# A change to a kernel

A Trainium2 kernel in raw Bass. Each change is traced through the code before it is run; then its result is given, and at the end why.

## The inputs

From the reference program:

~~~python
D_MODEL = 1024
BATCH = 1
SEQ = 1024
DEPTH = 2
DEC_BATCH = 8
DEC_SEQ = 8
PAST_LEN = 1024
PAGE_SIZE = 128
N_MIXERS = 2
N_A = (DEPTH + 1) // 2
N_B = DEPTH // 2
RW_HEAD = 64
RW_HEADS = D_MODEL // RW_HEAD
RW_DECAY_LORA = 64
RW_AAA_LORA = 64
RW_GATE_LORA = 160
RW_GN_EPS = 64e-5
ATT_GROUPS = ((128, 1), (512, 4), (2048, 16))
N_GROUPS = 3
ATT_HEADS = 8
ATT_HEAD_DIM = 64
ATT_WIDTH = ATT_HEADS * ATT_HEAD_DIM
ATT_SCALE = ATT_HEAD_DIM ** -0.5
ROT_DIM = ATT_HEAD_DIM // 4
ROPE_THETA = 500000.0
D_FF = 2816
CONV_W = 3
NORM_EPS = 1e-6
F32 = jnp.float32
kernel_name = 'hybrid_rwkv7_dilated_swa_convffn_step'
_drawn_inputs = setup_inputs
def setup_inputs(seed: int = 0) -> dict:
    key = jax.random.key(seed)
    ks = iter(jax.random.split(key, 64))
    nrm = lambda shape, scale=1.0: jax.random.normal(next(ks), shape, F32) * scale
    D = D_MODEL
    H, N = RW_HEADS, RW_HEAD
    F2 = 2 * D_FF
    wl = [min(w, PAST_LEN) for (w, _) in ATT_GROUPS]
    kvshape = lambda L: (N_B, DEC_BATCH, L, 2, ATT_HEADS, ATT_HEAD_DIM)
    return {
        'x_prompt': nrm((BATCH, SEQ, D)),
        'x_sample': nrm((DEC_BATCH, DEC_SEQ, D)),
        'state_shift': nrm((N_A, DEC_BATCH, D)),
        'state_wkv': nrm((N_A, DEC_BATCH, H, N, N), 0.3),
        'cache_kv_w128': nrm(kvshape(wl[0])),
        'cache_kv_w512': nrm(kvshape(wl[1])),
        'cache_kv_w2048': nrm(kvshape(wl[2])),
        'state_conv': nrm((DEPTH, DEC_BATCH, CONV_W - 1, F2)),
        'norm_g': 1.0 + nrm((DEPTH, 4, D), 0.05),
        'rw_mu': jax.random.uniform(next(ks), (N_A, 6, D), F32),
        'rw_wr': nrm((N_A, D, D), D ** -0.5),
        'rw_wk': nrm((N_A, D, D), D ** -0.5),
        'rw_wv': nrm((N_A, D, D), D ** -0.5),
        'rw_wo': nrm((N_A, D, D), D ** -0.5),
        'rw_w0': nrm((N_A, D), 0.5),
        'rw_w1': nrm((N_A, D, RW_DECAY_LORA), D ** -0.5),
        'rw_w2': nrm((N_A, RW_DECAY_LORA, D), 0.3 * RW_DECAY_LORA ** -0.5),
        'rw_a0': nrm((N_A, D), 0.5),
        'rw_a1': nrm((N_A, D, RW_AAA_LORA), D ** -0.5),
        'rw_a2': nrm((N_A, RW_AAA_LORA, D), 0.3 * RW_AAA_LORA ** -0.5),
        'rw_g1': nrm((N_A, D, RW_GATE_LORA), D ** -0.5),
        'rw_g2': nrm((N_A, RW_GATE_LORA, D), RW_GATE_LORA ** -0.5),
        'rw_kk': 0.85 + nrm((N_A, D), 0.05),
        'rw_ka': 1.0 + nrm((N_A, D), 0.05),
        'rw_rk': nrm((N_A, H, N), 0.1),
        'rw_lnx_g': 1.0 + nrm((N_A, D), 0.05),
        'rw_lnx_b': nrm((N_A, D), 0.02),
        'at_wqkv': nrm((N_B, D, 3 * N_GROUPS * ATT_WIDTH), D ** -0.5),
        'at_wo': nrm((N_B, ATT_WIDTH, D), ATT_WIDTH ** -0.5),
        'ff_wup': nrm((DEPTH, D, F2), D ** -0.5),
        'ff_conv_w': nrm((DEPTH, CONV_W, F2), CONV_W ** -0.5),
        'ff_conv_b': nrm((DEPTH, F2), 0.02),
        'ff_wdown': nrm((DEPTH, D_FF, D), D_FF ** -0.5),
    }
def setup_inputs(seed=0):
    import zlib
    import numpy as np
    out = dict(_drawn_inputs(seed))
    spreads = {}
    factors = {}
    for name, (base, spread) in spreads.items():
        noise = np.random.default_rng([zlib.crc32(name.encode()), seed]).standard_normal(out[name].shape)
        drawn = base * np.exp(spread * noise) if base else spread * noise
        out[name] = __import__('jax').numpy.asarray(drawn.astype(out[name].dtype))
    for name, factor in factors.items():
        out[name] = (out[name] * factor).astype(out[name].dtype)
    return out
~~~

## The kernel

This version passes the check below. Parts that the changes do not touch are left out, as marked.

~~~python
from contextlib import ExitStack
import numpy as np
import concourse.bass as bass
from concourse import mybir
F32 = mybir.dt.float32
ACT = mybir.ActivationFunctionType
ALU = mybir.AluOpType
AX = mybir.AxisListType
D, SEQ, NB, NS = 1024, 1024, 8, 8
P = 128
KT = D // P
T = SEQ + NB * NS
DFF = 2816
FT = DFF // P
PAIRS, HD, C = D // 128, 64, 64
NCH = T // C
# ... lines 17 to 37 left out
        self.ps = ctx.enter_context(nc.psum_tensor("ps", [P, 8, 512], F32))
# ... lines 39 to 98 left out
def tail(m, a, layer, src, kt, weights, mixed, reload=None):
    nc = m.nc
    PADW = SEQ + 2 + NB * (NS + 2)
# ... lines 102 to 110 left out
    with ExitStack() as ctx:
        sem = lambda n: ctx.enter_context(nc.semaphore(f"t{layer}_{n}"))
# ... lines 113 to 281 left out
        def _(act):
# ... lines 283 to 325 left out
            for n, (f, q, b) in enumerate(ups):
# ... lines 327 to 342 left out
                else:
                    act.activation(row[:, 2 + t0:2 + SEQ], ps[:, 0:SEQ - t0], ACT.Copy)
                    act.activation(pview(row)[:, :, 2:2 + NS], ps[:, SEQ - t0:w].rearrange("p (b s) -> p b s", b=NB),
# ... lines 346 to 356 left out
        def _(dve):
# ... lines 358 to 412 left out
            for f in range(FT):
# ... lines 414 to 418 left out
                for q, dst in enumerate((gate, cval)):
# ... lines 420 to 423 left out
                    dve.tensor_copy(keep[:, 2:18].rearrange("p (b s) -> p b s", b=NB),
                                    pview(row)[:, :, NS:NS + 2]).then_inc(kept, 1)
                    cw = lambda j: vec[:, s, 4 * q + j:4 * q + j + 1]
                    parts = ((dst[:, 0:SEQ], lambda j: row[:, j:j + SEQ]), (sview(dst), lambda j: pview(row)[:, :, j:j + NS]))
# ... lines 428 to 452 left out
def rwkv_inputs(m, a, scratch):
# ... lines 454 to 456 left out
    NU = 3 * PAIRS
    with ExitStack() as ctx:
        sem = lambda n: ctx.enter_context(nc.semaphore(f"in_{n}"))
# ... lines 460 to 497 left out
        def _(pool):
            pool.tensor_copy(last, m.H[:, :, SEQ - 1:T:NS]).then_inc(kept, 1)
        @block.vector
        def _(dve):
# ... lines 502 to 504 left out
            for k in range(KT):
                hs = m.H[:, k, SEQ:T].rearrange("p (b s) -> p b s", b=NB)
                xs = xx[:, k, SEQ:T].rearrange("p (b s) -> p b s", b=NB)
                dve.tensor_tensor(xs[:, :, 1:NS], hs[:, :, 0:NS - 1], hs[:, :, 1:NS], ALU.subtract)
# ... lines 509 to 518 left out
        def _(pe):
# ... lines 520 to 535 left out
            for j in range(3):
                with pe.Fori(0, PAIRS // 2) as i:
# ... lines 538 to 560 left out
def rwkv_core(m, a, scratch):
    nc = m.nc
    PC = NCH - 1
    SC = NCH - 1
    LAST = PAIRS - 1
    PIPE = [(0, "sa"), (0, "kn"), (0, "bonus"), (1, "sa")]
    for i in range(PAIRS):
# ... lines 568 to 571 left out
        PIPE += ([(i + 1, "bonus")] if i < LAST else []) + [(i, "t4"), (i, "z3"), (i, "x4"), (i, "t5"), (i, "z4"), (i, "y5"),
                                                            (i, "G"), (i, "H"), (i, "E"), (i, "N"), (i, "RP"), (i, "Y")]
        PIPE += ([(i + 2, "sa")] if i + 2 < PAIRS else []) + [(i, "g")]
# ... lines 575 to 579 left out
    for i, st in PIPE:
        for half in range(3 if st == "sa" else 2):
# ... lines 582 to 588 left out
            if st == "Y" and half == 1:
                in_chain = (PAIR[i, "Y", 0], p, recent[0])
# ... lines 591 to 594 left out
            who = "y" if st == "Y" else "a" if st in BY_ACT else "d"
            counts[who] += 1
            TAKEN[u] = (who, counts[who])
            if st != "Y":
# ... lines 599 to 602 left out
    def numbered(first, before, after, end):
        order = list(first)
        for i in range(PAIRS):
# ... lines 606 to 608 left out
    SUMS = numbered([(0, "levels"), (0, "keys")], ["vars"], ([], ["keys"], ["W", "U"]), [(LAST, "vars")])
    ACTS = numbered([(0, "squares"), (0, "roots"), (0, "powers")], ["deviations", "deviation_roots"],
                    (["queries"], ["squares", "roots", "powers"], ["U"]), [(LAST, "deviations"), (LAST, "deviation_roots")])
    with ExitStack() as ctx:
        sem = lambda n: ctx.enter_context(nc.semaphore(f"rw_{n}"))
# ... lines 614 to 616 left out
        full, outd, outa, ylocal, yfull, ytaken, am = (
            sem(n) for n in ("psum_full", "dve_out", "act_out", "y_local", "y_full", "y_out", "level_mask"))
        prep_d, gn_d, acts, small_ps = (sem(n) for n in ("prep_dve", "norm_dve", "act_done", "small_psum"))
# ... lines 620 to 626 left out
        ATc, KQc, RBc, RKc, BTc, KTc, VTc, QTc, BVc, AMc, Yc, Tc = (ch(row(r, n)) for r, n in (
            (m.big, 12), (m.big, 13), (m.big, 14), (m.big, 15), (m.big, 19), (m.big, 20), (m.big, 21),
            (m.w, 0), (m.w, 1), (m.w, 2), (m.w, 3), (m.w, 4)))
        Xc, Gc, Ec, Nc, Hc, Sc = KQc, KQc, ATc, AMc, Tc, QTc
# ... lines 631 to 648 left out
        pv = small(8 * PAIRS).rearrange("p (i n) -> p i n", i=PAIRS)
        pend = [small(PC + NB) for _ in range(2)]
        qm = small(NB * (C + NS))
        sout = small(9 * HD).rearrange("p (n v) -> p n v", n=9)
        sbc = small(NB * HD).rearrange("p (b v) -> p b v", b=NB)
        Ws, Us = small(HD), small(HD)
# ... lines 655 to 688 left out
        def _(sp):
# ... lines 690 to 693 left out
            fetch(Kk, PAIRS, ld_k)
# ... lines 695 to 700 left out
            fetch(V, 2 * PAIRS, ld_v)
            fetch(Rt[1], 1, ld_r[1])
            sp.dma_start(sbc, a["s0c"][0]).then_inc(ld_s, 16)
            wait_full(sp, 0, "sa", 2)
            sp.dma_start(lw, a["lw2"][1, :, 0:2, :]).then_inc(ld_w, 16)
            for i in range(PAIRS):
                if i < LAST:
                    sp.wait_ge(prep_d, prepared(i, "ready"))
                    fetch(Kk, PAIRS + i + 1, ld_k)
# ... lines 710 to 712 left out
                if i + 2 < PAIRS:
# ... lines 714 to 718 left out
                if i:
                    sp.wait_ge(std, (i - 1) * 17 + 17)
                    sp.dma_start(a["o_state"][i - 1], sout).then_inc(out_s, 16)
                    sp.dma_start(sbc, a["s0c"][i]).then_inc(ld_s, 16)
                if i < LAST:
                    wait_full(sp, i, "vt", 1)
                    fetch(V, 2 * PAIRS + i + 1, ld_v)
            sp.wait_ge(std, LAST * 17 + 17)
            sp.dma_start(a["o_state"][LAST], sout).then_inc(out_s, 16)
            sp.wait_ge(out_s, 16 * PAIRS)
        @block.gpsimd
        def _(pool):
            pool.memset(qm, 0.0).then_inc(zeroed, 1)
            pool.wait_ge(consts, 9 * 16)
            for i in range(PAIRS):
                for half, (c0, c1) in enumerate(((0, 8), (8, NCH))):
                    wait_taken(pool, i, "at", half)
                    pool.tensor_tensor(AMc[:, c0:c1, :], ATc[:, c0:c1, :], bc(lm[:, 0, :], c1 - c0), ALU.mult).then_inc(am, 1)
                pool.wait_ge(acts, ACTS[i, "U"])
                pool.tensor_tensor(um, bc(Us, NB), rowb.unsqueeze(2).broadcast_to([P, NB, HD]), ALU.mult)
                pool.tensor_tensor(vm, bc(VTc[:, SC, :], NB), rowb.unsqueeze(2).broadcast_to([P, NB, HD]),
                                   ALU.mult).then_inc(masked, 1)
        @block.scalar
        def _(act):
            def gates(i):
                for g, (t0, n) in enumerate(TB):
                    wait_full(act, i, "sa", g)
                    for q, (dst, bias) in enumerate(((SG, PW0), (A, PA0))):
                        ins = act.activation(dst[:, t0:t0 + n], m.ps[:, 2 * PAIR[i, "sa", g] + q, 0:n], ACT.Sigmoid, bias=col(i, bias))
                    ins.then_inc(outa, 1)
# ... lines 749 to 751 left out
            def squares(j):
                act.wait_ge(prep_d, prepared(j, "q0"))
                act.activation(EP, Qt[j % 2], ACT.Square).then_inc(acts, 1)
            def roots(j):
                act.wait_ge(small_ps, SUMS[j, "keys"])
                act.activation(rootk, m.ps[:, 6, 0:18], ACT.Sqrt).then_inc(acts, 1)
# ... lines 758 to 761 left out
            def inverse_powers(j):
# ... lines 763 to 766 left out
                act.activation(pend[j % 2][:, PC:PC + NB], EP[:, SEQ + NS - 1:T:NS], ACT.Copy).then_inc(acts, 1)
            def out(i, st, dst, scale=1.0):
# ... lines 769 to 772 left out
                act.activation(dst[:, SC, :], sample_psum(i, st), ACT.Copy, scale=scale).then_inc(outa, 1)
            def take_y(i, half):
                act.wait_ge(yfull, 2 * i + half + 1)
                ins = act.activation(octet(ch(YT), half), octet_ps(i, "Y", half), ACT.Copy)
                if half:
                    ins = act.activation(ch(YT)[:, SC, :], sample_psum(i, "Y"), ACT.Copy)
                ins.then_inc(ytaken, 1)
            def deviations(i):
                wait_taken(act, i, "mean", 1)
                act.activation(SQ, YT, ACT.Square).then_inc(acts, 1)
            def deviation_roots(i):
                act.wait_ge(small_ps, SUMS[i, "vars"])
                act.activation(rootv, m.ps[:, 7, 0:18], ACT.Sqrt, bias=m.eps[:, 1:2], scale=1.0 / HD).then_inc(acts, 1)
            act.wait_ge(consts, 9 * 16)
            gates(0)
# ... lines 788 to 792 left out
            gates(1)
            act.wait_ge(zeroed, 1)
            for i in range(PAIRS):
# ... lines 796 to 802 left out
                out(i, "vt", VTc)
                act.wait_ge(prep_d, prepared(i, "ready"))
                dst = qm.rearrange("p (b x) -> p b x", x=C + NS)[:, :, 0:NS]
                act.activation(dst, Qt[i % 2][:, SEQ:T].rearrange("p (b s) -> p b s", b=NB), ACT.Copy).then_inc(acts, 1)
# ... lines 807 to 821 left out
                out(i, "G", Gc, scale=-1.0)
                out(i, "H", Hc)
                act.wait_ge(small_ps, SUMS[i, "U"])
                act.activation(Us, m.ps[:, 7, 0:HD], ACT.Copy, scale=-1.0).then_inc(acts, 1)
                if i + 2 < PAIRS:
                    act.wait_ge(prep_d, prepared(i + 1, "ready"))
                    gates(i + 2)
# ... lines 829 to 837 left out
        def _(dve):
# ... lines 839 to 855 left out
            def inverse_norms(j):
                dve.wait_ge(acts, ACTS[j, "roots"])
# ... lines 858 to 872 left out
            def scale_r(j):
                dve.wait_ge(acts, ACTS[j, "powers"])
# ... lines 875 to 882 left out
            def mask(i, st, which, dst):
                for half in range(2):
                    wait_full(dve, i, st, half)
                    ins = dve.tensor_tensor(octet(dst, half), octet_ps(i, st, half), bc2(ms[:, which, :]), ALU.mult)
                    if half:
                        ins = dve.tensor_tensor(dst[:, SC, :], sample_psum(i, st), ms[:, which + 2, :], ALU.mult)
# ... lines 889 to 893 left out
            def sample_state(i):
                dve.wait_ge(stp, i * 16 + 16)
                dve.tensor_tensor(sout[:, 0:NB, :], m.ps[:, 6, :].rearrange("p (b v) -> p b v", b=NB), sbc, ALU.add)
# ... lines 897 to 899 left out
            def inverse_deviations(i):
                dve.wait_ge(acts, ACTS[i, "deviation_roots"])
# ... lines 902 to 912 left out
            def level(i, l):
                for half in range(2):
                    wait_full(dve, i, f"t{l}", half)
                    ins = dve.tensor_tensor(octet(Tc, half), octet_ps(i, f"t{l}", half), bc2(lt[:, l, :]), ALU.mult)
                    if half:
                        ins = dve.tensor_tensor(Tc[:, SC, :], sample_psum(i, f"t{l}"), lt[:, l, :], ALU.mult)
                    ins.then_inc(outd, 1)
            def update(i, st, dst):
                for half in range(2):
                    wait_full(dve, i, st, half)
                    ins = dve.tensor_tensor(octet(dst, half), octet(dst, half), octet_ps(i, st, half), ALU.subtract)
                    if half:
                        ins = dve.tensor_tensor(dst[:, SC, :], dst[:, SC, :], sample_psum(i, st), ALU.subtract)
                    ins.then_inc(outd, 1)
            def from_one(i, st, dst):
                for half in range(2):
                    wait_full(dve, i, st, half)
                    ins = dve.tensor_tensor(octet(dst, half), bc2(two), octet_ps(i, st, half), ALU.subtract)
                    if half and st == "t0":
                        ins = dve.tensor_tensor(dst[:, SC, :], two, sample_psum(i, st), ALU.subtract)
# ... lines 933 to 948 left out
            for i in range(PAIRS):
# ... lines 950 to 954 left out
                mask(i, "rb", 1, RBc)
                mask(i, "rk", 1, RKc)
# ... lines 957 to 984 left out
                dve.tensor_tensor(Ws, BVc[:, SC, :], m.ps[:, 6, 0:HD], ALU.add).then_inc(sampw, 1)
# ... lines 986 to 1016 left out
        def _(pe):
            def free(i, st, half):
                if BEFORE[i, st, half] is not None:
                    wait_taken(pe, *BEFORE[i, st, half])
            def project(i, st, lhs, rhs):
                for b, (t0, n) in enumerate(TB):
                    if b != 1:
                        free(i, st, b // 2)
                    mm = pe.matmul(block_ps(i, st, b), lhs, rhs[:, t0:t0 + n], start=True, stop=True)
                    if b:
                        mm.then_inc(full, 1)
            def gates(i, g):
                t0, n = TB[g]
                pe.wait_ge(ld_w, 16 * (i + 1))
                free(i, "sa", g)
                p = 2 * PAIR[i, "sa", g]
                for c in heads:
                    for q, r in enumerate(heads):
                        mm = pe.matmul(m.ps[c, p + q, 0:n], lw[r, q, c], lora[r, 0, t0:t0 + n], start=True, stop=True)
                mm.then_inc(full, 1)
            def out_gate(i, b, part):
                t0, n = TB[b]
                if part == 0:
                    pe.wait_ge(ld_g, 16 * (i + 1))
                    if b != 1:
                        free(i, "g", b // 2)
                    pe.matmul(block_ps(i, "g", b), lg[:, 0, :], lora[:, 1, t0:t0 + n], start=True, stop=False)
                else:
                    mm = pe.matmul(block_ps(i, "g", b), lg[0:32, 1, :], lora[0:32, 2, t0:t0 + n], start=False, stop=True)
                    if b:
                        mm.then_inc(full, 1)
            def sums(src, bank_):
                for j in range(9):
                    t0 = min(j * P, T - P)
                    mm = pe.matmul(m.ps[:, bank_, 2 * j:2 * j + 2], src[:, t0:t0 + P], bones[:, 0:P:64], start=True, stop=True)
                mm.then_inc(small_ps, 1)
            def spread(i, st, inv):
                for j in range(9):
                    b = j // 3
                    if j in (0, 6):
                        free(i, st, b // 2)
                    rows = slice(0, P) if j < 8 else slice(64, P)
                    n = P if j < 8 else 64
                    for h, r in enumerate(heads):
                        mm = pe.matmul(m.ps[r, 2 * PAIR[i, st, b // 2] + b % 2, (j % 3) * P:(j % 3) * P + n],
                                       inv[rows, 2 * j + h:2 * j + h + 1].broadcast_to([n, 64]), m.ident[rows, rows],
                                       start=True, stop=True)
                    if j in (5, 8):
                        mm.then_inc(full, 1)
            def key_sums(j):
                pe.wait_ge(acts, ACTS[j, "squares"])
                if j > 1:
                    pe.wait_ge(std, (j - 2) * 17 + 17)
                sums(EP, 6)
            def key_norms(j):
                pe.wait_ge(prep_d, prepared(j, "inv"))
                spread(j, "kn", invk)
            def bonus(j):
                pe.wait_ge(prep_d, prepared(j, "rkr"))
                project(j, "bonus", bones, EI)
            def means(i):
                wait_taken(pe, i, "Y", 1)
                project(i, "mean", mean64, YT)
            def var_sums(i):
                pe.wait_ge(acts, ACTS[i, "deviations"])
                sums(SQ, 7)
            def var_norms(i):
                pe.wait_ge(gn_d, i + 1)
                spread(i, "vn", invv)
            def side(h, c, kind):
                return heads[h ^ (c % 2 if kind == "crossed" else 0)]
            def chunks(i, st, parts, source, target, before=None, last=NCH):
                for half in range(2):
                    free(i, st, half)
                    if before is not None:
                        before(half)
                    for c0 in range(8 * half, min(8 * half + 9, last), 2):
                        for q, (lhs, rhs) in enumerate(parts):
                            for c in range(c0, min(c0 + 2, 8 if half == 0 else last)):
                                for h in range(2):
                                    r, o = side(h, c, source), side(h, c, target)
                                    bank, col0 = place(i, st, c)
                                    mm = pe.matmul(m.ps[o, bank, col0:col0 + C], lhs[r, c, :], rhs[r, c, :] if len(rhs.shape) == 3 else rhs[r],
                                                   start=(q == 0), stop=(q == len(parts) - 1))
                    mm.then_inc(full, 1)
            def y_part(i, c, lhs, rhs, start, stop, source, width=(0, C)):
                bank, col0 = place(i, "Y", c)
                for h in range(2):
                    r, o = side(h, c, source), heads[h]
# ... lines 1106 to 1111 stand in the diff
                    mm = pe.matmul(m.ps[r, 7, l * C:(l + 1) * C], lm[r, l, :], two[r], start=True, stop=True)
            mm.then_inc(small_ps, 1)
            for g in range(3):
                gates(0, g)
            key_sums(0)
            key_norms(0)
            bonus(0)
            for g in range(3):
                gates(1, g)
            for i in range(PAIRS):
                ahead = i + 1 if i < LAST else None
                Qch, Rch = ch(Qt[i % 2]), ch(Rt[i % 2])
                pe.wait_ge(prep_d, prepared(i, "ready"))
                chunks(i, "at", [(Bc, Qch)], "plain", "crossed")
                chunks(i, "kq", [(Kc, Qch)], "plain", "crossed")
                if i:
                    means(i - 1)
                chunks(i, "rb", [(Bc, Rch)], "plain", "crossed")
                chunks(i, "rk", [(Kc, Rch)], "plain", "crossed")
                chunks(i, "bt", [(Bc, two)], "plain", "crossed")
                if i:
                    var_sums(i - 1)
                chunks(i, "kt", [(Kc, two)], "plain", "crossed")
                chunks(i, "vt", [(Vc, two)], "plain", "crossed")
                if i:
                    var_norms(i - 1)
                chunks(i, "qt", [(Qch, two)], "plain", "plain")
                chunks(i, "bv", [(KQc, VTc)], "crossed", "plain",
                       lambda half: (wait_taken(pe, i, "vt", half), wait_taken(pe, i, "kq", half)))
                chunks(i, "t0", [(AMc, two)], "crossed", "crossed", lambda half: pe.wait_ge(am, 2 * i + half + 1))
                if ahead:
                    key_sums(ahead)
                for l in range(1, 6):
                    if l == 3 and ahead:
                        key_norms(ahead)
                    if l == 4 and ahead:
                        bonus(ahead)
                    def ready_t(half):
                        wait_taken(pe, i, f"x{l - 1}" if l > 1 else "t0", half)
                    def ready_x(half):
                        wait_taken(pe, i, f"t{l}", half)
                        wait_taken(pe, i, f"z{l - 1}", half)
                    chunks(i, f"t{l}", [(ATc, Xc)], "crossed", "plain", ready_t)
                    chunks(i, f"z{l - 1}", [(Xc, two)], "crossed", "plain")
                    if l < 5:
                        chunks(i, f"x{l}", [(Yc, Tc)], "plain", "crossed", ready_x)
                    else:
                        chunks(i, "y5", [(Tc, Yc)], "plain", "plain", ready_x)
                pe.wait_ge(acts, ACTS[i, "queries"])
                pe.wait_ge(ld_s, 16 * (i + 1))
                if i:
                    pe.wait_ge(std, (i - 1) * 17 + 17)
                for b in range(NB):
                    for r in heads:
                        mm = pe.matmul(m.ps[r, 6, 0:C], qm[r, b * C:(b + 1) * C], sbc[r, b, :], start=(b == 0), stop=(b == NB - 1))
                mm.then_inc(small_ps, 1)
                chunks(i, "G", [(Yc, BVc)], "plain", "crossed",
                       lambda half: (wait_taken(pe, i, "bv", half), wait_taken(pe, i, "y5", half)))
                chunks(i, "H", [(Yc, QTc)], "plain", "crossed")
                pe.wait_ge(sampw, i + 1)
                for r in heads:
                    mm = pe.matmul(m.ps[r, 7, 0:HD], Yc[r, SC, :], Ws[r], start=True, stop=True)
                mm.then_inc(small_ps, 1)
# ... lines 1175 to 1193 stand in the diff
                    for r in heads:
                        mm = pe.matmul(m.ps[r, 6 + c % 2, 0:HD], Ec[r, c, :], Sc[r, c - 1, :], start=True, stop=True)
                    mm.then_inc(stp, 1)
                    if c == 1:
                        wait_taken(pe, i, "RP", 1)
                    if c in (1, 8):
                        pe.wait_ge(ylocal, 2 * i + (2 if c == 8 else 1))
# ... lines 1201 to 1208 stand in the diff
                pe.wait_ge(masked, i + 1)
                for q, (lhs, rhs) in enumerate(((BTc, um), (KTc, vm))):
                    for r in heads:
                        mm = pe.matmul(m.ps[r, 6, :], lhs[r, SC, :], rhs[r].rearrange("p b v -> p (b v)"), start=(q == 0), stop=(q == 1))
                mm.then_inc(stp, 1)
            means(LAST)
            var_sums(LAST)
            var_norms(LAST)
AO_TILE = 13
def prompt_attention(m, a, scratch):
    nc = m.nc
    SLOTS = [(i, g) for i in range(AP_) for g in range(3)]
    NSLOT = len(SLOTS)
    STEPS = [[("Q", 0)], [("Q", 1)], [("Q", 2), ("rQ", 0)], [("K", 0), ("rQ", 1)], [("K", 1), ("rQ", 2)], [("K", 2), ("rK", 0)],
             [("V", 0), ("rK", 1)], [("V", 1), ("rK", 2)], [("V", 2)], [("T", 0), ("T", 1)]]
    PIECES = [(s, p) for s in range(NSLOT) for step in STEPS for p in step]
    NUMBER = {p: n for n, p in enumerate(PIECES)}
    TAKEN, counts = {}, {"a": 0, "d": 0}
    for s, p in PIECES:
        who = "d" if p[0] in ("rQ", "rK") else "a"
        counts[who] += 1
        TAKEN[s, p] = (who, counts[who])
    with ExitStack() as ctx:
        sem = lambda n: ctx.enter_context(nc.semaphore(f"pa_{n}"))
        consts, proj, pta, ptd, roped, kvst = (
            sem(n) for n in ("consts", "proj", "proj_act", "proj_dve", "roped", "kv_stored"))
        sfull, biased, maxed, expd, ptfull, pt, nfull, ntaken = (
            sem(n) for n in ("scores", "biased", "maxed", "exp", "pt_psum", "pt", "out_psum", "out"))
        diff, wexp = sem("diff"), sem("weight_exp")
        wl = [sem(f"wl{n}") for n in range(3)]
        bt = lambda n: m.big[:, n * T:(n + 1) * T]
        Q, K, V, R, QP, COS, SIN = [bt(0), bt(4)], [bt(1), bt(5)], bt(2), bt(3), bt(6)[:, 0:SEQ], bt(20), bt(21)
        rows = {"Q": Q, "K": K, "V": [V, V]}
        NMZ0 = [tiles(m.big, 7 * T, 3, T), tiles(m.tmp, 0, 3, SEQ)]
        NMZ12 = [tiles(m.big, 10 * T, 3, T), tiles(m.big, 17 * T, 3, T)]
        AO = tiles(m.big, AO_TILE * T, AP_, T)
        o = 3 * SEQ
        masks = m.tmp[:, o:o + 3 * P].rearrange("p (n k) -> p n k", n=3)
        rot = m.tmp[:, o + 384:o + 512]
        nm = m.tmp[:, o + 512:o + 528].rearrange("p (i h) -> p i h", i=8)
        zz = m.tmp[:, o + 528:o + 544].rearrange("p (i h) -> p i h", i=8)
        Vt = m.tmp[:, o + 544:o + 544 + 8 * P].rearrange("p (n j) -> p n j", n=8)
        wt = [tiles(m.w, n * D, KT, P) for n in range(3)]
        SM = [m.w[:, 3 * D + s * 1024:3 * D + s * 1024 + 512].rearrange("p (h k) -> p h k", h=2) for s in range(2)]
        PT = [m.w[:, 3 * D + s * 1024 + 512:3 * D + s * 1024 + 1024].rearrange("p (h k q) -> p h k q", h=2, k=2) for s in range(2)]
        def nmz(i, g):
            return NMZ0[i % 2] if g == 0 else NMZ12[g - 1]
        def tok(ap, g, n):
            if g == 0:
                return ap[..., n * P:(n + 1) * P]
            lead = "p" if len(ap.shape) == 2 else "p c"
            if g == 1:
                return ap[..., 0:SEQ].rearrange(f"{lead} (n j r) -> {lead} n r j", n=2, r=4)[..., n // 4, n % 4, :]
            return ap[..., 0:SEQ].rearrange(f"{lead} (j r) -> {lead} r j", r=16)[..., 2 * n:2 * n + 2, :]
        def stationary(ap, g, n):
            if g < 2:
                return [(slice(0, P), tok(ap, g, n))]
            one = ap[:, 0:SEQ].rearrange("p (j r) -> p r j", r=16)
            return [(slice(64 * r, 64 * r + 64), one[:, 2 * n + r, :]) for r in range(2)]
        def before(g, n):
            return (n - 1 if g == 0 and n else n - 4 if g == 1 and n >= 4 else None)
        def ring(s, p):
            return NUMBER[s, p] % 2
        def wait_piece(eng, s, p):
            eng.wait_ge(proj, NUMBER[s, p] + 1)
        def wait_taken(eng, s, p):
            who, count = TAKEN[s, p]
            eng.wait_ge(pta if who == "a" else ptd, count)
        block = ctx.enter_context(nc.Block())
        @block.sync
        def _(sp):
            def weights(s, t):
                i, g = SLOTS[s]
                sp.dma_start(wt[t], a["wqkv"][t * 12 + g * 4 + i]).then_inc(wl[t], 16)
            for t in range(3):
                weights(0, t)
            for t, n in ((rot, "c_rot"), (SIN, "c_sin"), (COS, "c_cos"), (masks, "c_amask")):
                sp.dma_start(t, a[n]).then_inc(consts, 16)
            for s, (i, g) in enumerate(SLOTS):
                for t, n in enumerate("QKV"):
# ... lines 1289 to 1300 left out
        def _(pe):
# ... lines 1302 to 1319 left out
            def transposes(s, p):
# ... lines 1321 to 1323 left out
                for n in range(4 * p[1], 4 * p[1] + 4):
                    for half, lhs in stationary(V, g, n):
                        dst = m.ps[half, ring(s, p), (n % 4) * P:(n % 4 + 1) * P]
                        if g < 2:
                            mm = pe.transpose(dst, lhs, m.ident[:, :])
                        else:
                            mm = pe.matmul(dst, lhs, m.ident[:, :], start=True, stop=True)
# ... lines 1331 to 1341 left out
            def scores(s, n):
# ... lines 1343 to 1347 left out
                for q, kt in ((0, before(g, n)), (1, n)):
                    for h in range(2):
# ... lines 1350 to 1352 left out
                        lhs = tok(Q[s % 2][r], g, n) if g < 2 else QP[r, n * P:(n + 1) * P]
                        mm = pe.matmul(m.ps[:, 2 + 2 * (n % 2) + h, q * P:(q + 1) * P], lhs, tok(K[s % 2][r], g, kt),
# ... lines 1355 to 1536 left out
def sampled_attention(m, a, scratch):
# ... lines 1538 to 1540 left out
    with ExitStack() as ctx:
        sem = lambda n: ctx.enter_context(nc.semaphore(f"sa_{n}"))
# ... lines 1543 to 1601 left out
        def _(pe):
# ... lines 1603 to 1607 left out
            def scores(i):
# ... lines 1609 to 1619 left out
                for bank, c0, n, g, rhs in jobs:
                    for b in range(2):
                        for c in range(AP_):
                            mm = pe.matmul(m.ps[lane(c), bank, c0:c0 + n], qr[:, i, b, g, c, :], rhs(b, c), start=(b == 0), stop=(b == 1))
                mm.then_inc(sfull, 1)
            def turn(i):
# ... lines 1626 to 1632 left out
                for n, (c0, w) in enumerate(cols):
                    mm = pe.transpose(m.ps[0:w, 3 + n // 4, (n % 4) * P:(n % 4 + 1) * P], ss[:, c0:c0 + w], m.ident[:, :])
# ... lines 1635 to 1683 left out
        def _(dve):
            dve.wait_ge(zeroed, 1)
            dve.wait_ge(qkv_in, 48)
            for i in range(ROUNDS):
                for b in range(2):
                    for h in range(2):
                        r0 = 16 * b + NS * h
                        t0 = (2 * i + b) * NS
                        ins = dve.tensor_copy(qr[64 * h:64 * h + 64, i, b, :, :, r0:r0 + NS], q12[64 * h:64 * h + 64, :, :, t0:t0 + NS])
            ins.then_inc(queries, 1)
            dve.wait_ge(base_in, 64)
            for i in range(ROUNDS):
# ... lines 1696 to 1701 left out
                c0 = 0
                for n in range(3):
                    dve.scalar_tensor_tensor(out=ss[:, c0:c0 + CW[n]], in0=m.ps[:, n, 0:CW[n]], scalar=SCALE,
                                             in1=mask[:, c0:c0 + CW[n]], op0=ALU.mult, op1=ALU.add).then_inc(biased, 1)
                    c0 += CW[n]
# ... lines 1707 to 1713 left out
                for h in range(2):
                    for b in range(2):
                        src = m.ps[64 * h:64 * h + 64, 3, b * P:(b + 1) * P].rearrange("p (c b h t) -> p c b h t", c=AP_, b=2, h=2)
                        t0 = SEQ + (2 * i + b) * NS
                        ins = dve.tensor_copy(AO[64 * h:64 * h + 64, :, t0:t0 + NS], src[:, :, b, h, :])
                ins.then_inc(placed, 1)
def hybrid_step(nc, a):
    rkv = nc.dram_tensor("rkv_scratch", [3 * PAIRS, P, T], F32, kind="Internal").ap()
    qkv = nc.dram_tensor("qkv_scratch", [3, 3 * AP_, P, NB * NS], F32, kind="Internal").ap()
# ... lines 1723 to 1738 left out
def _constants():
# ... lines 1740 to 1754 left out
    same = s // NS == t // NS
    c["c_masks"] = np.stack([s < t, s <= t, (s < t) & same, (s <= t) & same], 1).astype(f)
    c["c_rowb"] = (tok[:, None] // NS == np.arange(NB)[None]).astype(f)
    r = np.ones(T, f)
    r[0:SEQ:C] = 0
    r[SEQ:T:NS] = 0
# ... lines 1761 to 1769 left out
    pos = np.concatenate([np.arange(SEQ), np.tile(SEQ + np.arange(NS), NB)]).astype(f)
# ... lines 1771 to 1778 left out
    rb, rt = i // 64, i % NS
    sm = np.full((NB // 2, P, 1344), NEG, f)
    for rnd in range(NB // 2):
        k0 = np.arange(128)
        sm[rnd][:, 0:128] = np.where(k0[None] >= rt[:, None], 0, NEG)
        nb_, nt = np.arange(64) // NS, np.arange(64) % NS
# ... lines 1785 to 1797 left out
def _rwkv_arrays(inp):
# ... lines 1799 to 1806 left out
    lw2 = np.zeros((PAIRS, P, 4, P), np.float32)
    cut = lambda w: w.reshape(w.shape[0], PAIRS, P).transpose(1, 0, 2)
# ... lines 1809 to 1813 left out
    pv = np.zeros((PAIRS, P, 8), np.float32)
    for j, n in enumerate(("rw_w0", "rw_a0", "rw_kk", "rw_ka", "rw_rk", "rw_lnx_g", "rw_lnx_b")):
        pv[:, :, j] = g(n).reshape(PAIRS, P)
    r["pv"] = pv
    s0 = g("state_wkv").reshape(NB, PAIRS, 2, HD, HD).transpose(1, 2, 4, 0, 3)
    r["s0c"] = np.ascontiguousarray(s0).reshape(PAIRS, P, NB, HD)
    bd = np.zeros((PAIRS, 2, HD, NB, 2, HD), np.float32)
    for h in range(2):
        bd[:, h, :, :, h] = s0[:, h]
    r["s0bd"] = bd.reshape(PAIRS, P, NB, P)
    return r
def _attention_arrays(inp):
# ... lines 1826 to 1828 left out
    c0 = np.asarray(inp["cache_kv_w128"])[0]
    c1 = np.asarray(inp["cache_kv_w512"])[0]
    c2 = np.asarray(inp["cache_kv_w2048"])[0]
    c2 = c2.reshape(NB, SEQ // 16, 16, 2, 8, HD)[:, :, 0:NS].reshape(NB, -1, 2, 8, HD)
    kv = np.concatenate([c0, c1, c2], 1)
# ... lines 1834 to 1849 left out
_OUTS = {"o_y": (P, KT, T), "o_shift": (P, KT, 1 + NB), "o_state": (PAIRS, P, 9, HD),
         "o_k": (3 * AP_, P, T), "o_v": (3 * AP_, P, T), "o_conv": (2, 2 * FT, P, 2 + 2 * NB)}
def kernel(**inputs):
# ... lines 1853 to 1855 left out
    x = np.concatenate([inp["x_prompt"][0], inp["x_sample"].reshape(NB * NS, D)])
# ... lines 1857 to 1865 left out
    st = o["o_state"].reshape(PAIRS, 2, HD, 9, HD).transpose(3, 0, 1, 4, 2).reshape(9, 2 * PAIRS, HD, HD)
# ... lines 1867 to 1870 left out
    s_kv = [c(kv[g][SEQ:]).reshape(1, NB, NS, 2, 2 * AP_, HD) for g in range(3)]
    return (c(y[0:SEQ])[None], c(y[SEQ:]).reshape(NB, NS, D), c(sh[0])[None, None], c(st[8])[None, None], *p_kv,
            c(conv[:, :, 0:2].transpose(0, 2, 1))[:, None], c(sh[1:])[None], c(st[0:8])[None], *s_kv,
            c(conv[:, :, 2:].reshape(2, 2 * DFF, NB, 2).transpose(0, 2, 3, 1)))
~~~

## The check

Each version is built for the chip and then run in the instruction-level simulator with its race detector on. The run must end, and the outputs must be finite and agree with the reference within bounds. A version can fail by a data race, a semaphore race, a deadlock, NaN or inf, wrong values, a read of memory that it has not written, or a refusal by the build. The simulator fills memory that was never written with NaN and refuses most reads of bytes that still belong to an earlier tile.

## Change 1, to the kernel above

~~~diff
--- before.py
+++ after.py
@@ -1106,6 +1106,18 @@
                     mm = pe.matmul(m.ps[o, bank, col0 + width[0]:col0 + width[1]], lhs[r], rhs[r],
                                    start=start, stop=stop, skip_group_check=True)
                 return mm
+            def y_local(i, c0):
+                for q, (lhs, rhs) in enumerate(((Gc, RBc), (VTc, RKc))):
+                    for c in (c0, c0 + 1):
+                        mm = y_part(i, c, lhs[:, c, :], rhs[:, c, :], c0 % 8 == 0 and q == 0, False, "crossed")
+                if c0 % 8 == 6:
+                    mm.then_inc(ylocal, 1)
+            def y_samples(i, Rch):
+                pe.wait_ge(acts, ACTS[i, "U"])
+                for b in range(NB):
+                    y_part(i, SC, sbc[:, b, :], Rch[:, SC, b * NS:(b + 1) * NS], False, False, "plain", (b * NS, (b + 1) * NS))
+                y_part(i, SC, Us, RBc[:, SC, :], False, False, "plain")
+                y_part(i, SC, VTc[:, SC, :], RKc[:, SC, :], False, True, "plain")
             pe.wait_ge(consts, 9 * 16)
             for l in range(6):
                 for r in heads:
@@ -1175,19 +1187,9 @@
                 chunks(i, "E", [(Hc, BTc)], "crossed", "plain", lambda half: wait_taken(pe, i, "H", half), PC)
                 chunks(i, "N", [(BTc, Gc), (KTc, VTc)], "crossed", "plain", lambda half: wait_taken(pe, i, "G", half), PC)
                 chunks(i, "RP", [(Hc, RBc)], "crossed", "plain", None, PC)
-                for half in range(2):
-                    free(i, "Y", half)
-                    if half == 1:
-                        pe.wait_ge(acts, ACTS[i, "U"])
-                    for c0 in range(8 * half, 8 * half + 8, 2):
-                        for q, (lhs, rhs) in enumerate(((Gc, RBc), (VTc, RKc))):
-                            for c in (c0, c0 + 1):
-                                mm = y_part(i, c, lhs[:, c, :], rhs[:, c, :], c0 % 8 == 0 and q == 0, False, "crossed")
-                    mm.then_inc(ylocal, 1)
-                for b in range(NB):
-                    y_part(i, SC, sbc[:, b, :], Rch[:, SC, b * NS:(b + 1) * NS], False, False, "plain", (b * NS, (b + 1) * NS))
-                y_part(i, SC, Us, RBc[:, SC, :], False, False, "plain")
-                y_part(i, SC, VTc[:, SC, :], RKc[:, SC, :], False, True, "plain")
+                free(i, "Y", 0)
+                for c0 in range(0, 8, 2):
+                    y_local(i, c0)
                 wait_taken(pe, i, "E", 1)
                 for c in range(1, PC):
                     pe.wait_ge(std, i * 17 + c)
@@ -1201,8 +1203,14 @@
                     mm = y_part(i, c, Sc[:, c - 1, :], Rch[:, c, :], False, True, "plain")
                     if c in (7, 15):
                         mm.then_inc(yfull, 1)
-                    if c in (1, 3, 5) and i + 2 < PAIRS:
-                        gates(i + 2, c // 2)
+                    if c <= 4:
+                        if c == 1:
+                            free(i, "Y", 1)
+                        y_local(i, 8 + 2 * (c - 1))
+                    if c == 5:
+                        y_samples(i, Rch)
+                    if c in (2, 4, 6) and i + 2 < PAIRS:
+                        gates(i + 2, c // 2 - 1)
                     if c in (7, 8, 9, 10, 12, 13):
                         out_gate(i, (c - 7) // 2 if c < 11 else 2, (0, 1, 0, 1, None, 0, 1)[c - 7])
                 pe.wait_ge(std, i * 17 + PC)
~~~

### Trace

1. The diff, hunk by hunk.
 - Hunk 1 adds `y_local(i, c0)`: two chunks of Gc·RBc and VTc·RKc into the "Y" banks, with a `ylocal` increment when `c0 % 8 == 6`. It also adds `y_samples(i, Rch)`: a wait on `acts`, then sbc, Us and VTc products into chunk SC.
 - Hunk 2 replaces both halves of local work and the sample block by `free(i, "Y", 0)` and c0 = 0, 2, 4, 6.
 - Hunk 3 adds, inside the chain over c, `free(i, "Y", 1)` at c = 1, `y_local` for c = 1 to 4 and `y_samples` at c = 5. It moves `gates(i + 2, ...)` from c = 1, 3, 5 to c = 2, 4, 6.

2. Sizes. T = 1024 + 64 = 1088, C = 64, NCH = 17, PC = SC = 16. The chain `for c in range(1, PC)` runs c = 1 to 15. The added `y_local(i, 8 + 2 * (c - 1))` gives c0 = 8, 10, 12, 14, so chunks 8 to 15 are each done once. Chunks 0 to 7 are done before the chain. The old loops covered the same 16 chunks.

3. Does `ylocal` keep its values? For pair i, c0 = 6 satisfies 6 % 8 == 6 and gives 2i+1. c0 = 14 satisfies 14 % 8 == 6 and gives 2i+2. No other c0 does so. The printed waits are `pe.wait_ge(ylocal, 2 * i + (2 if c == 8 else 1))` at c = 1 and c = 8. At c = 1 the value 2i+1 comes from work issued before the chain. At c = 8 the value 2i+2 comes from the trip c = 4. Each wait follows its increment on the same queue, so neither can block. For i = 0 the values are 1 and 2, for i = 7 they are 15 and 16. The increment is on the last matmul of the call, and the Trainium skill's TensorE page says matmuls complete in program order, so it covers all earlier ones.

4. Does every accumulation onto chunk c follow its local part? `y_part(i, c, Sc[:, c - 1, :], ...)` for c = 8 to 15 uses `start=False`, behind the c = 8 wait. Chunks 8 and 9 are written at c = 1, and chunks 14 and 15 at c = 4. Chunks 1 to 7 are covered by 2i+1. That closes the order.

5. Start flags. The old expression `c0 % 8 == 0 and q == 0` is kept, so c0 = 0 and c0 = 8 carry start for chunks (0,1) and (8,9). Could the later start at c0 = 8 clear bits that half 0 still accumulates on? The clear reaches the whole 2 KiB bank in the written quadrants. `in_chain = (PAIR[i, "Y", 0], p, recent[0])` names half 0's pair, half 1's pair p, and one more. The allocation lines are left out. Half 0's first chunks and half 1's nine chunks cannot share a pair: `octet_ps(i, "Y", half)` reads eight chunks of 64 columns per half, half 1 also has the sample chunk, and old half 1 was filled before half 0 was evacuated. A shared pair of two banks holds 16 chunks at most, not 17. The pairs are distinct, so the late clear does not reach half 0.

6. Samples and bits. At c = 5 the sample products all use `start=False`. Their bank had its bits cleared by the c0 = 8 trip at c = 1, and no earlier trip of this pair wrote the sample columns. The first b product at each eight-column window overwrites, then Us and VTc products add. Between c = 1 and c = 5 only chunks 8 to 15 are written there, on other columns. The relative order start, local, samples is the old one. The sample matmuls did not wait on `ylocal` before either, and they touch different columns from the local chunks.

7. Is half 1's bank pair free when first written? `if c == 1: free(i, "Y", 1)` stands directly ahead of `y_local(i, 8)`, and nothing else writes half 1 earlier. Could another unit claim the pair between the old place and the new? The only PE work between is half 0's local part, the first state product in bank 7 (`6 + c % 2`), the RP wait and chunk 1. The first `gates` is now at c = 2, after the allocation. The unit order stays RP, Y0, Y1, sa0, sa1, sa2, g, as PIPE has it.

8. Deadlock at that `free`? The waited take belongs to a unit before Y, such as N or RP. It was met earlier with less PE work issued, so it is met now. `wait_taken(pe, i, "RP", 1)` also stands before it at c = 1.

9. Gates. `c // 2 - 1` for c = 2, 4, 6 gives g = 0, 1, 2, each once, under `i + 2 < PAIRS`. `full` is incremented in order sa0, sa1, sa2 and then by `out_gate` at c = 8 onwards, so sa2 at c = 6 stays ahead of g, whose first part is at c = 7. The `wait_full` numbers stay right. Can a delayed gate block a cycle? ACT runs `act.wait_ge(prep_d, prepared(i + 1, "ready"))` and then `gates(i + 2)`. It therefore holds at g = 0, 1, 2 until PE reaches c = 2, 4, 6. For a cycle, DVE would have to wait for ACT's gates before serving `std` up to i*17 + 6, where before it needed only up to i*17 + 5. DVE's chain lines are left out. The printed gates outputs SG and A serve pair i + 2, whose preparation belongs to the following pair, and ACT's evacuation of Y half 0 waits for yfull at c = 7, later than c = 6. No printed line makes step 6 of the chain depend on them.

10. Are the operands of the later local part still intact? Reads are Gc (= KQc), RBc, RKc and VTc, chunks 8 to 15, during c = 1 to 4. The chain's state goes to Sc = QTc, with Ec = ATc, Nc = AMc and Hc = Tc. None is an operand of `y_local`. The next writers of RBc and RKc are `mask(i+1, "rb"/"rk")`, each behind `wait_full` on chunks PE issues after the whole chain. VTc is rewritten by `out(i+1, "vt", VTc)`, again behind a later PE product. KQc is next written from the "kq" product of i+1. In-order matmul completion makes each of these cover the moved reads.

11. Sample operands at c = 5: sbc, Us, Rch[SC], RBc[SC], RKc[SC], VTc[SC]. `sp.dma_start(sbc, a["s0c"][i])` waits for std (i-1)*17+17, which follows the last product of pair i-1, past its c = 5. Us is rewritten by ACT only after SUMS "U" of the next pair. Its first write is covered by `pe.wait_ge(acts, ACTS[i, "U"])`, now in `y_samples`. Local half 1 lost that wait, but reads no Us. Pool only reads Us and VTc. RP uses `last` = PC, so Rch[SC] is not touched by it. The refill of Rt is in lines left out, but the same tile is read by PE at c = 15, so a refill safe for that read is later than c = 5.

12. Does ACT read half 1 before the samples land? `take_y(i, 1)` waits for `yfull` 2i+2, raised at c = 15, ten trips after c = 5. `take_y(i, 0)` reads half 0's pair at 2i+1 (c = 7), when PE has finished with half 0. The half-1 writes lie in another pair, so no bank collision arises.

13. Python scope: `mm` in `y_local` is local, and the `mm.then_inc(yfull, 1)` at c = 7 and 15 comes directly after the `y_part` of that trip. `mm.then_inc(stp, 1)` precedes it, on its own product. Nothing is attached to a wrong instruction.

14. Weighing: no fault is met. The riskiest new access is the start matmul of chunk 8 inside the chain, closed by `free(i, "Y", 1)` at c = 1 and by the separate pair of half 1. The remaining doubt is a waiter on `ylocal`, or a DVE dependence, in lines left out. The forecast is that the work is only spread along the chain and the version passes.

Verdict before the run: it passes the check (chance of passing: 90 in 100).

### Result

The version failed with a data race.

~~~text
PsumBankConflict: PSUM bank conflict (core 0): PE WRITE(ps) and the earlier Activation READ(ps) both use PSUM bank 7, partitions 0-31, and nothing orders them: the earlier instruction is Activation instruction #159 and engine PE is only synchronized with Activation instructions through #158.
Prior Instruction I-1063 : ACT Activation wait:S[rw_small_psum]>=5 out=[dt.float32@sb_tmp_set+4664:[[5216, 128], [1, 64]]] in=[dt.float32@ps_set+3584:[[4096, 128], [1, 64]], 0, -1, 0] func=ActivationFunctionType.Copy  update:S[rw_act_done]++1
Current Instruction I-4480 :  PE Matmult wait:S[rw_state]>=1 out=[dt.float32@ps_set+3584:[[4096, 64], [1, 64]]] in=[dt.float32@sb_w_set:[[5632, 64], [1, 64]], dt.float32@sb_big_set+13120:[[23936, 64], [1, 64]]] start_tensor_calc=True stop_tensor_calc=True tile_size=(64, 64) tile_position=(0, 0) 
~~~

## Trying a fix

In pair 0 ACT's instruction #159 reads bank 7 to make `Us`: its wait for 5 on `rw_small_psum` is SUMS "U" (levels, two keys, W, U). The PE matmul waiting for `rw_state` 1 is the chain's product at c = 1, which writes bank `6 + c % 2` = 7. PE knows ACT only through #158. The old half-1 `pe.wait_ge(acts, ACTS[i, "U"])` stood before the chain and ordered that read as well as the sample operand. Change 1 put it in `y_samples`, at c = 5, after four state products. A repair must supply this wait before the first state product; directly before the loop keeps half 0's local work ahead of it. Bank 6 needs none: its `Ws` read is covered by `sampw`.

~~~diff
--- before.py
+++ after.py
@@ -1114,5 +1114,4 @@
                     mm.then_inc(ylocal, 1)
             def y_samples(i, Rch):
-                pe.wait_ge(acts, ACTS[i, "U"])
                 for b in range(NB):
                     y_part(i, SC, sbc[:, b, :], Rch[:, SC, b * NS:(b + 1) * NS], False, False, "plain", (b * NS, (b + 1) * NS))
@@ -1192,4 +1191,5 @@
                     y_local(i, c0)
                 wait_taken(pe, i, "E", 1)
+                pe.wait_ge(acts, ACTS[i, "U"])
                 for c in range(1, PC):
                     pe.wait_ge(std, i * 17 + c)
~~~

PE now waits for ACT's copy into `Us` before any chain product writes bank 7, and the same wait still covers `Us` at c = 5. It cannot close a cycle: the copy needs only the earlier "U" product, and the original kernel made this wait before the chain too. What remains is a second fault hidden by the first, likely in a left-out wait on `ylocal` or on the moved gates. That risk is small beside the restored order. Chance of passing: 88 in 100.

The patched version passed the check.

The run confirms that the wait before the chain removes the race and that no second fault appears; it was not run on a chip. The patch cures the fault and keeps the spread work. It gives up only a start of the chain ahead of ACT's copy. One count in the try is wrong: `y_samples` follows five state products, because the product of trip c = 5 comes ahead of `if c == 5:`. The try also says that the copy needs only the earlier "U" product. The copy stands behind `out(i, "G", Gc, scale=-1.0)` and `out(i, "H", Hc)` in ACT's queue, and so needs their products too. PE issues those before the chain, and the original kernel made the same wait after half 0's local work, so the patch adds no cycle there.

## Why change 1 failed

The rule that decides the case is that a wait on an instruction's completion orders its reads as well as its output. Before the change, `pe.wait_ge(acts, ACTS[i, "U"])` at half 1 of the local work held every state product behind ACT's copy out of bank 7. The `std` wait at c = 1 does not bring PE's knowledge of ACT up to that copy.

A chip is exposed too. The Trainium skill's PSUM page says a TensorE write and a ScalarE access on one bank and quadrant at once raise `PSUM_COLLISION` and spoil the read. Even without overlap, an early write would replace the product that Us needs. Whether timing on a chip would ever bring the two together is not run.

The trace in hindsight. Step 11 is the one that failed. It followed the moved wait only as a guard of Us: "Local half 1 lost that wait, but reads no Us." It assumed the wait protected nothing else. The products at c = 1 to 5 lost that wait too, since `y_samples` comes after the product of its own trip; those at c = 1, 3 and 5 write bank 7. Step 7 even named "the first state product in bank 7 (`6 + c % 2`)" and asked only about the Y pair. Setting the copy's source `m.ps[:, 7, 0:HD]` beside that destination would have shown the pair.

Step 12 ruled out a bank collision only for the half-1 writes in the Y pairs and did not look at bank 7, and step 14 chose the wrong access as the riskiest. Two slips did not decide the case. Step 7 counts half 0's local part between the old and the new place of `free(i, "Y", 1)`, but that part precedes both places. Step 9 has `out_gate` raise `full` from c = 8, but `if b:` leaves out block 0, so its increments come at c = 10 and c = 13. The patched version keeps the work where step 1 describes it and moves only the wait.

To carry over. When a semaphore wait is moved later, list every access that the awaited instruction makes, and those of the earlier instructions whose completion the wait also covers, reads as well as outputs. Check each instruction that the wait used to precede and no longer does against those PSUM banks and SBUF bytes.
